# A change to a kernel

A Trainium2 kernel in raw Bass for eight cores. Each change is traced through the code before it is run; then its result is given, and at the end why.

## The inputs

From the reference program:

~~~python
D_MODEL = 1024
BATCH = 8
SEQ = 4096
DEPTH = 1
PLE_DIM = 256
MIX_WIDTH = D_MODEL
SSM_WIDTH = MIX_WIDTH // 2
POOL_WIDTH = MIX_WIDTH - SSM_WIDTH
SSM_GROUP = 16
SSM_GROUPS = SSM_WIDTH // SSM_GROUP
SSM_STATE = 64
POOL_WINDOWS = (2, 4, 8, 16)
POOL_GROUPS = len(POOL_WINDOWS)
POOL_GROUP_WIDTH = POOL_WIDTH // POOL_GROUPS
POOL_PAD = max(POOL_WINDOWS)
D_FF = 2816
FFN_RES = 0.5
EPS = 1e-6
DT_MIN = 1e-3
DT_MAX = 1e-1
def setup_inputs(seed: int = 0) -> dict:
    key = jax.random.key(seed)
    ks = iter(jax.random.split(key, 48))
    f32 = jnp.float32
    def nrm(shape, scale):
        return jax.random.normal(next(ks), shape, f32) * scale
    def gain(shape):
        return 1.0 + nrm(shape, 0.02)
    x = nrm((BATCH, SEQ, D_MODEL), 1.0)
    p = nrm((DEPTH, BATCH, SEQ, PLE_DIM), 1.0)
    ffn1_norm = gain((DEPTH, D_MODEL))
    ffn1_w1 = nrm((DEPTH, D_MODEL, D_FF), D_MODEL ** -0.5)
    ffn1_w3 = nrm((DEPTH, D_MODEL, D_FF), D_MODEL ** -0.5)
    ffn1_w2 = nrm((DEPTH, D_FF, D_MODEL), D_FF ** -0.5)
    mix_norm = gain((DEPTH, D_MODEL))
    w_in = nrm((DEPTH, D_MODEL, MIX_WIDTH), D_MODEL ** -0.5)
    a_re = -0.5 + nrm((DEPTH, SSM_GROUPS, SSM_STATE), 0.01)
    a_im = math.pi * jnp.arange(SSM_STATE, dtype=f32)[None, None, :] + nrm((DEPTH, SSM_GROUPS, SSM_STATE), 0.01)
    log_dt = jax.random.uniform(next(ks), (DEPTH, SSM_GROUPS), f32, math.log(DT_MIN), math.log(DT_MAX))
    b_re = nrm((DEPTH, SSM_GROUPS, SSM_STATE, SSM_GROUP), (2 * SSM_GROUP) ** -0.5)
    b_im = nrm((DEPTH, SSM_GROUPS, SSM_STATE, SSM_GROUP), (2 * SSM_GROUP) ** -0.5)
    c_re = nrm((DEPTH, SSM_GROUPS, SSM_GROUP, SSM_STATE), (2 * SSM_STATE) ** -0.5)
    c_im = nrm((DEPTH, SSM_GROUPS, SSM_GROUP, SSM_STATE), (2 * SSM_STATE) ** -0.5)
    d_skip = nrm((DEPTH, SSM_WIDTH), 1.0)
    w_glu = nrm((DEPTH, SSM_WIDTH, SSM_WIDTH), SSM_WIDTH ** -0.5)
    b_glu = nrm((DEPTH, SSM_WIDTH), 0.01)
    w_pool = nrm((DEPTH, POOL_GROUPS, POOL_GROUP_WIDTH, POOL_GROUP_WIDTH), POOL_GROUP_WIDTH ** -0.5)
    pool_scale = gain((DEPTH, POOL_WIDTH))
    ssm_out_norm = gain((DEPTH, SSM_WIDTH))
    pool_out_norm = gain((DEPTH, POOL_WIDTH))
    w_out = nrm((DEPTH, MIX_WIDTH, D_MODEL), MIX_WIDTH ** -0.5)
    ffn2_norm = gain((DEPTH, D_MODEL))
    ffn2_w1 = nrm((DEPTH, D_MODEL, D_FF), D_MODEL ** -0.5)
    ffn2_w3 = nrm((DEPTH, D_MODEL, D_FF), D_MODEL ** -0.5)
    ffn2_w2 = nrm((DEPTH, D_FF, D_MODEL), D_FF ** -0.5)
    ple_gate_norm = gain((DEPTH, D_MODEL))
    w_ple_gate = nrm((DEPTH, D_MODEL, D_MODEL), D_MODEL ** -0.5)
    w_ple_proj = nrm((DEPTH, PLE_DIM, D_MODEL), PLE_DIM ** -0.5)
    ple_norm = gain((DEPTH, D_MODEL))
    final_norm = gain((D_MODEL,))
    return {'x': x, 'p': p,
            'ffn1_norm': ffn1_norm, 'ffn1_w1': ffn1_w1, 'ffn1_w3': ffn1_w3, 'ffn1_w2': ffn1_w2,
            'mix_norm': mix_norm, 'w_in': w_in,
            'a_re': a_re, 'a_im': a_im, 'log_dt': log_dt, 'b_re': b_re, 'b_im': b_im,
            'c_re': c_re, 'c_im': c_im, 'd_skip': d_skip, 'w_glu': w_glu, 'b_glu': b_glu,
            'w_pool': w_pool, 'pool_scale': pool_scale,
            'ssm_out_norm': ssm_out_norm, 'pool_out_norm': pool_out_norm, 'w_out': w_out,
            'ffn2_norm': ffn2_norm, 'ffn2_w1': ffn2_w1, 'ffn2_w3': ffn2_w3, 'ffn2_w2': ffn2_w2,
            'ple_gate_norm': ple_gate_norm, 'w_ple_gate': w_ple_gate, 'w_ple_proj': w_ple_proj,
            'ple_norm': ple_norm, 'final_norm': final_norm}
~~~

## The kernel

This version passes the check below. Parts that the changes do not touch are left out, as marked.

~~~python
import math
from contextlib import ExitStack
import numpy as np
import concourse.bass as bass
import concourse.mybir as mybir
from concourse.bass_utils import run_bass_kernel_spmd
F32 = mybir.dt.float32
BF16 = mybir.dt.bfloat16
I32 = mybir.dt.int32
AF = mybir.ActivationFunctionType
ALU = mybir.AluOpType
D = 1024
SEQ = 4096
W = 512
# ... lines 15 to 36 left out
BPOS = {n: i for i, n in enumerate(BLOCKS)}
def build_program(n_win=NWIN):
    nc = bass.Bass("TRN2", target_bir_lowering=False, dynamic_dma_scratch_size=4096)
    def din(name, shape, dt=F32):
        return nc.dram_tensor(name, list(shape), dt, kind="ExternalInput").ap()
    x = din("x", [NWIN, 128, 8, W])
    pin = din("p", [NWIN, 128, 2, W])
    wpack = din("wpack", [len(BLOCKS), 128, 2, HALF])
    wpool_d = din("wpool", [128, 512])
    cols_d = din("cols", [128, 64])
    dcol_d = din("dcol", [128, 32])
    s5a_d = din("s5a", [128, 3, 16])
    s5b_d = din("s5b", [128, 2, 16, 16])
    s5c_d = din("s5c", [128, 2, 16, 16])
    ident_d = din("ident", [128, 128])
    cmask_d = din("cmask", [128, 128])
    pcorr_d = din("pcorr", [128, 4, 16])
    out = nc.dram_tensor("out", [NWIN, 128, 8, W], F32, kind="ExternalOutput").ap()
    scratch = nc.dram_tensor("wscratch", [len(BLOCKS), 128, SLOT], BF16, kind="Internal").ap()
    ffns = [(0, 1), (1, 1)]
    for i in range(n_win):
        ffns.append((i, 2))
# ... lines 59 to 70 stand in the diff
        rm_nr[("mix", w)] = len(rm_nr) + 1
        hm_nr[("mix", w)] = 8 * len(hm_nr)
        number(*[("P", w, mt) for mt in range(4)])
        number(*[("Z", w, s) for s in range(8)])
        number(("U", w, 0), ("U", w, 1))
        number(*[("V", w, q4) for q4 in range(4)])
    def number_x(xw):
        number_sum(("x", xw))
        rf_nr[("x", xw)] = len(rf_nr) + 1
    def number_embed(v):
        number(*[("E", v, mt) for mt in range(8)])
        number_sum(("e", v))
    def number_ple_norm(v):
        number_sum(("ple", v))
        rm_nr[("ple", v)] = len(rm_nr) + 1
        hm_nr[("gate", v)] = 8 * len(hm_nr)
    def number_fin(v):
        number_sum(("fin", v))
        rm_nr[("fin", v)] = len(rm_nr) + 1
    def number_back(w, v=None):
# ... lines 91 to 106 left out
        number_sum(("f2", w))
        rf_nr[("f2", w)] = len(rf_nr) + 1
    LAST = n_win - 1
# ... lines 110 to 131 left out
    def phase(f, w, side):
        n0 = len(loads)
# ... lines 134 to 139 left out
        phases.append((f, w, range(n0, len(loads))))
# ... lines 141 to 151 left out
    load_nr = {key: n for n, key in enumerate(loads)}
    direct = [key for key in loads[0:19]] + [("win_pool", 0), ("win_ssm", 0)]
    direct_nr = {key: b for b, key in enumerate(direct)}
    slot_level, level = {}, [0] * NSLOT
    for n, key in enumerate(loads):
        if key not in direct_nr:
            level[n % NSLOT] += 16
        slot_level[key] = level[n % NSLOT]
    with ExitStack() as st:
        def sb(name, shape, dt):
            return st.enter_context(nc.sbuf_tensor("sb_" + name, list(shape), dt))
        def sem(name):
            return st.enter_context(nc.semaphore(name))
# ... lines 165 to 182 left out
        sqF = sb("sqF", [128, 8, W], BF16)
# ... lines 184 to 213 left out
        sqM = hnM
# ... lines 215 to 227 left out
        sm = vpf[:, 0:640].rearrange("p (a c) -> p a c", a=40)
        smi = vpf[:, 640:656].bitcast(I32)
        pw = vpf[:, 656:944].rearrange("p (k r g) -> p k r g", k=9, r=2)
        bbar = vpf[:, 944:1456].rearrange("p (a g c) -> p a g c", a=2, g=16)
        TE = vpf[:, 1456:1968].rearrange("p (c g) -> p c g", g=16)
        plf = pooled[:].rearrange("p a b -> p (a b)").bitcast(F32)
        s5b = plf[:, 0:512].rearrange("p (a g c) -> p a g c", a=2, g=16)
        s5c = plf[:, 512:1024].rearrange("p (a g c) -> p a g c", a=2, g=16)
        gtmp = Uf[:, 0:128]
        are, aim, ldt = s5a[:, 0, :], s5a[:, 1, :], s5a[:, 2, :]
        def S(i):
            return sm[:, i, :]
        f_full = sem("f_full")
        silu_done = sem("silu_done")
        hid_done = sem("hid_done")
        d_done = sem("d_done")
        d_sq = sem("d_sq")
        hnF_ready = sem("hnF_ready")
# ... lines 246 to 251 stand in the diff
        rt_M = sem("rt_M")
        rt_E = sem("rt_E")
        const_in = sem("const_in")
        const_ok = sem("const_ok")
        wpool_in = sem("wpool_in")
        p_in = sem("p_in")
        w_cast = [sem("w_cast%d" % b) for b in range(len(BLOCKS))]
        w_in = [sem("w_in%d" % s) for s in range(NSLOT)]
        stage_in = [sem("stage_in%d" % t) for t in range(3)]
        cast_done = sem("cast_done")
        x_back = [sem("x_back%d" % k) for k in range(8)]
        out_done = [sem("out_done%d" % k) for k in range(8)]
        xr_in = [sem("xr_in%d" % s) for s in range(4)]
        x_sq = sem("x_sq")
        pro_act = sem("pro_act")
        pro_dve = sem("pro_dve")
        rt_ready = sem("rt_ready")
        dve_step = sem("dve_step")
# ... lines 270 to 279 left out
        o_sq = sem("o_sq")
# ... lines 281 to 285 left out
        def bank(key):
            return psum[:, 4 + tiles[key] % 3, :]
        def bankb(key):
            return psb[:, 4 + tiles[key] % 3, :]
        def full(key):
            return m_full, tiles[key] + 1
        def freed(key):
            return m_free[tiles[key] % 3], tiles[key] // 3 + 1
        def sum_full(key):
            return s_full, sums[key] + 1
        def up_bank(m, second):
            return psum[:, 2 * (m % 2) + second, :]
        def dn_bank(dt_):
            return psum[:, dt_ % 4, :]
        def up_full(q, m, second):
            return f_full, 52 * q + 2 * m + second + 1
        def dn_full(q, dt_):
            return f_full, 52 * q + 44 + dt_ + 1
# ... lines 304 to 307 left out
                return cast_done, 2 * direct_nr[key] + 2
            return w_in[load_nr[key] % NSLOT], slot_level[key]
        def used_up(key):
            name, w = key
            if name[0] == "f":
                q = fq[(w, int(name[1]))]
                return up_full(q, 2 * int(name[5:]) + 1, 1) if name[3:5] == "up" else dn_full(q, int(name[5:]))
            last = {"win_ssm": ("Z", w, 7), "win_pool": ("P", w, 3), "glu": ("G", w, 3), "wout0": ("O", w, 3), "wout1": ("O", w, 7),
                    "gate0": ("g", w, 3), "gate1": ("g", w, 7), "proj": ("E", w, 7)}
            return full(last[name])
        @block.tensor
        def tensor_program(pe):
            def begin(key):
                t = tiles[key]
                if t >= 3:
                    pe.wait_ge(m_free[t % 3], t // 3)
            def begin_sum(key):
                if sums[key] > 0:
# ... lines 326 to 331 stand in the diff
                ins.then_inc(m_full, 1)
            def ffn(w, f, side):
                q = fq[(w, f)]
                for m in range(NM):
                    next(side, None)
                    blk = ("f%d_up%d" % (f, m // 2), w)
                    if m % 2 == 0:
                        pe.wait_ge(*loaded(blk))
                    for second in range(2):
                        if m >= 2:
                            pe.wait_ge(hid_done, NM * q + m - 1)
                        elif q > 0:
                            pe.wait_ge(d_done, 8 * (q - 1) + 4 + 2 * m + second + 1)
                        for k in range(8):
                            if m == 0 and second == 0:
                                pe.wait_ge(hnF_ready, 8 * q + k + 1)
                            o = (((m % 2) * 2 + second) * 8 + k) * 128
                            ins = pe.matmul(up_bank(m, second), lhsT=slot_of(blk)[:, o:o + 128], rhs=hnF[:, k, :], start=k == 0, stop=k == 7)
                        ins.then_inc(f_full, 1)
                for dt_ in range(8):
                    next(side, None)
                    blk = ("f%d_dn%d" % (f, dt_), w)
                    pe.wait_ge(*loaded(blk))
                    if dt_ == 0:
                        pe.wait_ge(silu_done, NM * q + 21)
                    elif dt_ >= 4:
                        pe.wait_ge(d_done, 8 * q + dt_ - 3)
                    for k in range(NM):
                        if dt_ == 0 and k >= 20:
                            pe.wait_ge(hid_done, NM * q + k + 1)
                        ins = pe.matmul(dn_bank(dt_), lhsT=slot_of(blk)[:, k * 128:(k + 1) * 128], rhs=hid[:, k, :], start=k == 0, stop=k == NM - 1)
                    ins.then_inc(f_full, 1)
                for _ in side:
# ... lines 365 to 382 left out
            def turn(w, kc):
                if kc == 0:
                    for qq in range(4):
                        pe.wait_ge(*freed(("Y", w, qq)))
                key = ("T", w, kc)
                begin(key)
                for t in range(8):
                    for ph in range(2):
                        hp = slice(ph * 64, ph * 64 + 64)
                        ins = pe.transpose(bankb(key)[hp, t * 64:(t + 1) * 64], Y2[hp, t, kc * 64:(kc + 1) * 64], identb[hp, hp])
                ins.then_inc(m_full, 1)
            def pool_out(w, gi):
                if gi == 0:
                    if w == 0:
                        pe.wait_ge(wpool_in, 16)
                    pe.wait_ge(pool_ready, w + 1)
                key = ("W", w, gi)
                begin(key)
                pe.matmul(bank(key), lhsT=wpool[:, gi * 128:(gi + 1) * 128], rhs=pooled[:, gi, :], start=True, stop=True).then_inc(m_full, 1)
            def sum_pool_out(w):
                begin_sum(("pool", w))
                for k in range(4):
                    pe.wait_ge(*freed(("W", w, k)))
# ... lines 406 to 416 stand in the diff
                    pe.wait_ge(*loaded(blk))
                if m == 0:
                    pe.wait_ge(hnM_ready, hm_nr[("gate", v)] + 8)
                begin(("g", v, m))
                product(("g", v, m), lambda k: slot_of(blk)[:, ((m % 4) * 8 + k) * 128:((m % 4) * 8 + k + 1) * 128], hnM, 8)
            def sum_fin(v):
                begin_sum(("fin", v))
                for k in range(8):
                    pe.wait_ge(fin_sq, 8 * v + k + 1)
                    ins = add_up(sqF, k, 8)
                ins.then_inc(s_full, 1)
            def ssm_gate(w, mt):
                if mt == 0:
                    pe.wait_ge(*loaded(("glu", w)))
                    for kc in range(4):
                        pe.wait_ge(*freed(("T", w, kc)))
                begin(("G", w, mt))
                product(("G", w, mt), lambda k: slot_of(("glu", w))[:, (mt * 4 + k) * 128:(mt * 4 + k + 1) * 128], ysb, 4)
            def sum_ssm(w):
                begin_sum(("ssm", w))
                for k in range(4):
                    pe.wait_ge(yg_sq, 4 * w + k + 1)
                    ins = add_up(sqM, k, 4)
                ins.then_inc(s_full, 1)
            def mix_out(w, m):
                blk = ("wout%d" % (m // 4), w)
                if m % 4 == 0:
                    pe.wait_ge(*loaded(blk))
                if m == 0:
                    pe.wait_ge(yn, 8 * w + 8)
# ... lines 447 to 463 stand in the diff
                key = ("Z", w, s)
                begin(key)
                for k in range(8):
                    ins = pe.matmul(bank(key)[0:64, :], lhsT=hnM[:, k, s:W:8], rhs=slot_of(("win_ssm", w))[:, k * 512:(k + 1) * 512], start=k == 0, stop=k == 7)
                ins.then_inc(m_full, 1)
            def chunk_in(w, gb):
                if gb == 0:
                    for s in range(8):
                        pe.wait_ge(*freed(("Z", w, s)))
                key = ("U", w, gb)
                begin(key)
                for gg in range(16):
                    g = gb * 16 + gg
                    ins = pe.transpose(bankb(key)[:, gg * 64:(gg + 1) * 64], Z2f[:, g * 128:(g + 1) * 128], identb[0:64, 0:64])
                ins.then_inc(m_full, 1)
            def chunk_state(w, q4):
                if q4 == 0:
                    if w == 0:
                        pe.wait_ge(rt_ready, 32)
                        for g in (29, 30, 31):
                            pe.wait_ge(*freed(("PT", g)))
                    for gb in range(2):
                        pe.wait_ge(*freed(("U", w, gb)))
                key = ("V", w, q4)
                begin(key)
                ri = q4 // 2
                for half in range(2):
                    for g8 in range(8):
                        g = half * 16 + (q4 % 2) * 8 + g8
                        ins = pe.matmul(bank(key)[half * 64:(half + 1) * 64, g8 * 64:(g8 + 1) * 64], lhsT=PT[:, g, ri * 64:(ri + 1) * 64],
                                        rhs=U[:, g, :], start=True, stop=True)
                ins.then_inc(m_full, 1)
            def pool_in(w, mt):
                if mt == 0:
                    pe.wait_ge(*loaded(("win_pool", w)))
                    pe.wait_ge(hnM_ready, hm_nr[("mix", w)] + 8)
# ... lines 500 to 505 stand in the diff
                    ins = add_up(sqF, k, 8)
                ins.then_inc(s_full, 1)
            def embed(v, mt):
                if mt == 0:
                    pe.wait_ge(p_in, 16 * (v + 1))
                    pe.wait_ge(*loaded(("proj", v)))
# ... lines 512 to 522 stand in the diff
                sum_x(1)
                yield
                yield
                pe.wait_ge(pro_dve, 4)
                for g in range(32):
                    gp = g % 16
                    hs = slice((g // 16) * 64, (g // 16) * 64 + 64)
                    key = ("PT", g)
                    begin(key)
                    pe.transpose(bank(key)[:, 0:64], Pr[hs, gp, :], ident[hs, hs])
                    pe.transpose(bank(key)[:, 64:128], Pi[hs, gp, :], ident[hs, hs]).then_inc(m_full, 1)
                    if g % 6 == 5 or g == 31:
                        yield
                yield
                yield
                pe.wait_ge(pro_dve, 5)
                for g in range(32):
                    gp = g % 16
                    hs = slice((g // 16) * 64, (g // 16) * 64 + 64)
# ... lines 542 to 547 left out
            def front_back(w):
# ... lines 549 to 573 left out
                for _ in range(4):
# ... lines 575 to 607 left out
            def front(i):
                w, xw = i + 1, i + 2
# ... lines 610 to 612 left out
                for _ in range(3):
# ... lines 614 to 635 left out
                sum_x(xw)
# ... lines 637 to 689 left out
            def last_embeds():
# ... lines 691 to 703 left out
                for _ in range(3):
# ... lines 705 to 707 left out
                for _ in range(3):
# ... lines 709 to 729 left out
        def scalar_program(act):
            def square(dst, src, sem_):
                act.activation(out=dst, in_=src, func=AF.Square, bias=0.0, scale=1.0).then_inc(sem_, 1)
            def root(key, dst, sem_, inv_n):
# ... lines 734 to 736 left out
                act.wait_ge(s_free, sums[key] + 1)
                act.activation(out=dst[:], in_=dst[:], func=AF.Exp, bias=0.0, scale=-0.5).then_inc(sem_, 1)
                nc.scalar.preload_act_table_set("silu_and_others")
            def read_out(key, dst, src):
                act.wait_ge(*full(key))
                act.copy(out=dst, in_=src).then_inc(m_free[tiles[key] % 3], 1)
            def ffn(w, f, side):
                q = fq[(w, f)]
# ... lines 745 to 750 left out
                for dt_ in range(8):
                    next(side, None)
                    act.wait_ge(d_done, 8 * q + dt_ + 1)
                    square(sqF[:, dt_, :], hT[:, w % 2, dt_, :], d_sq)
                for _ in side:
                    pass
            def gelu_sq(w, qq):
                act.wait_ge(*full(("Y", w, qq)))
                if qq >= 2:
                    act.wait_ge(*freed(("Y", w, qq - 2)))
# ... lines 761 to 765 left out
            def pool_scaled(w, gi):
# ... lines 767 to 769 left out
                act.activation(out=sqF[:, gi, :], in_=bank(key), func=AF.Square, bias=0.0, scale=pscw[:, gi:gi + 1]).then_inc(m_free[tiles[key] % 3], 1)
            def ple_tanh(v, m):
# ... lines 772 to 775 left out
                act.activation(out=tb[:, m % 4, :], in_=bank(key), func=AF.Tanh, bias=0.0, scale=0.5).then_inc(m_free[tiles[key] % 3], 1)
            def fin_square(v, m):
                act.wait_ge(e_added, 8 * v + m + 1)
                square(sqF[:, m, :], hT[:, v % 2, m, :], fin_sq)
            def ssm_tanh(w, mt):
                key = ("G", w, mt)
                act.wait_ge(*full(key))
                act.activation(out=tb[:, mt, :], in_=bank(key), func=AF.Tanh, bias=bglu2[:, mt:mt + 1], scale=0.25).then_inc(m_free[tiles[key] % 3], 1)
            def ssm_square(w, k):
                act.wait_ge(yg, 4 * w + k + 1)
                square(sqM[:, k, :], yf[:, k, :], yg_sq)
            def out_square(w, m):
                act.wait_ge(*freed(("O", w, m)))
                square(sqM[:, m, :], hT[:, w % 2, m, :], o_sq)
# ... lines 790 to 793 left out
            def reload(xw, *ks):
                for k in ks:
                    if xw >= 2:
                        act.wait_ge(out_done[k], 16 * (xw - 1))
                    act.dma_start(out=hT[:, xw % 2, k, :], in_=x[xw, :, k, :]).then_inc(x_back[k], 16)
            def embed(v, mt):
                key = ("E", v, mt)
                act.wait_ge(*full(key))
                act.activation(out=e_bf[:, mt, :], in_=bank(key), func=AF.Copy, bias=0.0, scale=ple2[:, mt:mt + 1])
                square(sqF[:, mt, :], bank(key), m_free[tiles[key] % 3])
# ... lines 804 to 827 left out
            def x_square(k):
                act.wait_ge(xr_in[k % 4], 16 * (1 + k // 4))
                square(sqF[:, k, :], xr[:, k % 4, :], x_sq)
# ... lines 831 to 853 left out
            def front_back(w):
                root(("mix", w), rstdM, rt_M, 1.0 / D)
# ... lines 856 to 887 left out
                for _ in range(4):
# ... lines 889 to 927 left out
                root(("f2", w), rstdF, rt_F, 1.0 / D)
            def front(i):
                w, xw = i + 1, i + 2
                yield
                root(("mix", w), rstdM, rt_M, 1.0 / D)
                for _ in range(4):
# ... lines 934 to 955 left out
                root(("x", xw), rstdF, rt_F, 1.0 / D)
# ... lines 957 to 963 left out
            def back(w):
# ... lines 965 to 969 left out
                root(("ple", v), rstdM, rt_M, 1.0 / D)
# ... lines 971 to 985 left out
                act.wait_ge(*freed(("Y", w, 2)))
                act.wait_ge(*freed(("Y", w, 3)))
# ... lines 988 to 1043 left out
                root(("f2", w), rstdF, rt_F, 1.0 / D)
# ... lines 1045 to 1047 left out
            def last_embeds():
                v = LAST - 1
                root(("ple", v), rstdM, rt_M, 1.0 / D)
# ... lines 1051 to 1099 left out
            for k in range(8):
                act.wait_ge(x_back[k], 16)
                square(sqF[:, k, :], hT[:, 0, k, :], x_sq)
# ... lines 1103 to 1112 left out
            root(("ple", LAST), rstdM, rt_M, 1.0 / D)
# ... lines 1114 to 1117 left out
            for m in range(4, 8):
                fin_square(LAST, m)
            root(("fin", LAST), rstdM, rt_M, 1.0 / D)
            store(LAST, *range(8))
            for k in range(8):
                act.wait_ge(out_done[k], 16 * n_win)
        @block.vector
        def vector_program(dve):
            steps = [0]
            def step(ins):
                steps[0] += 1
                ins.then_inc(dve_step, 1)
                dve.wait_ge(dve_step, steps[0])
            def tt(o, a, b, op):
                return dve.tensor_tensor(out=o, in0=a, in1=b, op=op)
            def ts(o, a, s1, s2, op0, op1=None):
                if s2 is None:
                    return dve.tensor_scalar(out=o, in0=a, scalar1=s1, scalar2=None, op0=op0)
# ... lines 1136 to 1141 stand in the diff
                    next(side, None)
                    dve.wait_ge(silu_done, NM * q + m + 1)
                    dve.wait_ge(*up_full(q, m, 1))
                    tt(hid[:, m, :], silu_t[:, m % 2, :], up_bank(m, 1), ALU.mult).then_inc(hid_done, 1)
                for dt_ in range(8):
                    next(side, None)
                    dve.wait_ge(*dn_full(q, dt_))
                    if f == 1:
# ... lines 1150 to 1155 stand in the diff
                dve.wait_ge(pro_act, 5)
                angle(0.25)
                dve.wait_ge(pro_act, 6)
                a_r, a_i = pw[:, 1, 0, :], pw[:, 1, 1, :]
                step(tt(a_r, S(3), S(5), ALU.mult))
                step(tt(a_i, S(3), S(4), ALU.mult))
                step(dve.memset(pw[:, 0, 0, :], 1.0))
                step(dve.memset(pw[:, 0, 1, :], 0.0))
                yield
                def mul2(o, a, b, c, d, op):
                    step(tt(S(6), a, b, ALU.mult))
                    step(tt(S(7), c, d, ALU.mult))
                    step(tt(o, S(6), S(7), op))
                for k in range(2, 9):
                    pr, pi_, qr, qi = pw[:, k - 1, 0, :], pw[:, k - 1, 1, :], pw[:, k, 0, :], pw[:, k, 1, :]
                    mul2(qr, pr, a_r, pi_, a_i, ALU.subtract)
                    mul2(qi, pr, a_i, pi_, a_r, ALU.add)
                    if k % 3 == 2:
                        yield
                mul2(S(6), are, are, aim, aim, ALU.add)
                step(dve.reciprocal(out=S(8), in_=S(6)))
                step(ts(S(9), a_r, -1.0, None, ALU.add))
                mul2(S(6), S(9), are, a_i, aim, ALU.add)
# ... lines 1179 to 1183 left out
                mul2(S(6), p8r, p8r, p8i, p8i, ALU.add)
# ... lines 1185 to 1192 left out
                for L in (1, 2, 4, 8, 16, 32):
# ... lines 1194 to 1202 left out
                    step(tt(di, di, TE[:, 0:L, :], ALU.add))
# ... lines 1204 to 1208 left out
                def cmul(o_r, o_i, xr_, xi_, yr, yi, t):
# ... lines 1210 to 1214 left out
                    return tt(o_i, o_i, t, ALU.add)
# ... lines 1216 to 1239 left out
                for g4 in range(4):
# ... lines 1241 to 1248 left out
                    ins = tt(Pi[:, gs, :], Tc[2], Tc[3], ALU.add)
# ... lines 1250 to 1256 left out
                for g in range(32):
# ... lines 1258 to 1261 left out
                    tt(gtmp, bank(key)[:, 0:128], cmask[:], ALU.mult).then_inc(m_free[tiles[key] % 3], 1)
                    dve.wait_ge(*freed(key))
                    dve.scalar_tensor_tensor(out=RTt[:, g, :], in0=ident[:], scalar=dcol[:, g:g + 1], in1=gtmp,
                                             op0=ALU.mult, op1=ALU.add).then_inc(rt_ready, 1)
# ... lines 1266 to 1276 left out
            def gelu_cubic(w, qq):
# ... lines 1278 to 1280 left out
                dve.scalar_tensor_tensor(out=g1, in0=g1, scalar=1.0 / 0.044715, in1=bank(key), op0=ALU.add, op1=ALU.mult).then_inc(g_cubic, 1)
            def gelu_out(w, qq):
# ... lines 1283 to 1285 left out
                for gg in range(4):
                    ins = dve.scalar_tensor_tensor(out=yo[:, gg, :, :], in0=tb[:, 2 + qq % 2, gg * 128:(gg + 1) * 128].rearrange("p (t c) -> p t c", t=8),
                                                   scalar=1.0, in1=bank(key)[:, gg * 128:(gg + 1) * 128].rearrange("p (t c) -> p t c", t=8),
                                                   op0=ALU.add, op1=ALU.mult)
                ins.then_inc(m_free[tiles[key] % 3], 1)
            def turned(w, kc):
                key = ("T", w, kc)
                dve.wait_ge(*full(key))
                dve.tensor_copy(out=ysb[:, kc, :].rearrange("p (c t) -> p t c", t=8),
                                in_=bankb(key)[:, 0:512].rearrange("p (t c) -> p t c", t=8)).then_inc(m_free[tiles[key] % 3], 1)
            def gate_norm(v, *ks):
                if ks[0] == 0:
                    dve.wait_ge(rt_M, rm_nr[("ple", v)])
                for k in ks:
                    scaled(hnM[:, k, :], hT[:, v % 2, k, :], cols[:, C_GATE + k:C_GATE + k + 1], rstdM).then_inc(hnM_ready, 1)
            def gated(v, m):
                dve.wait_ge(*freed(("g", v, m)))
                dve.scalar_tensor_tensor(out=tb[:, m % 4, :], in0=tb[:, m % 4, :], scalar=1.0, in1=e_bf[:, m, :],
                                         op0=ALU.add, op1=ALU.mult).then_inc(eg, 1)
# ... lines 1305 to 1314 left out
            def ssm_gated(w, mt):
                if mt == 0:
                    dve.wait_ge(yn, 8 * w + 4)
                dve.wait_ge(*freed(("G", w, mt)))
                dve.scalar_tensor_tensor(out=yf[:, mt, :], in0=tb[:, mt, :], scalar=1.0, in1=ysb[:, mt, :],
                                         op0=ALU.add, op1=ALU.mult).then_inc(yg, 1)
# ... lines 1321 to 1324 left out
            def mixed_in(w, m):
# ... lines 1326 to 1328 left out
                tt(h, h, bank(key), ALU.add).then_inc(m_free[tiles[key] % 3], 1)
            def ffn2_norm(w, k):
                if k == 0:
                    dve.wait_ge(rt_F, rf_nr[("f2", w)])
                scaled(hnF[:, k, :], hT[:, w % 2, k, :], cols[:, C_FFN2 + k:C_FFN2 + k + 1], rstdF).then_inc(hnF_ready, 1)
            def mix_norm(w, *ks):
                if ks[0] == 0:
                    dve.wait_ge(rt_M, rm_nr[("mix", w)])
                for k in ks:
                    scaled(hnM[:, k, :], hT[:, w % 2, k, :], cols[:, C_MIX + k:C_MIX + k + 1], rstdM).then_inc(hnM_ready, 1)
            def x_norm(xw, k):
                if k == 0:
                    dve.wait_ge(rt_F, rf_nr[("x", xw)])
                dve.wait_ge(xr_in[k % 4], 16 * (4 * (xw - 1) + 3 + k // 4))
                scaled(hnF[:, k, :], xr[:, k % 4, :], cols[:, C_FFN1 + k:C_FFN1 + k + 1], rstdF).then_inc(hnF_ready, 1)
            def scan_in(w, part):
                if part == 0:
                    for q4 in range(4):
                        dve.wait_ge(*freed(("V", w, q4)))
                    tt(Wd[:, :, 0:16], Er, VV[:, :, 0:16], ALU.mult)
                    tt(tq1, Ei, VV[:, :, 16:32], ALU.mult)
                elif part == 1:
                    tt(Wd[:, :, 16:32], Er, VV[:, :, 16:32], ALU.mult)
                    step(tt(tq2, Ei, VV[:, :, 0:16], ALU.mult))
                else:
                    tt(Wd[:, :, 0:16], Wd[:, :, 0:16], tq1, ALU.subtract)
                    step(tt(Wd[:, :, 16:32], Wd[:, :, 16:32], tq2, ALU.add))
            def scan(r0, r1):
                if r0 == 0:
                    dve.tensor_copy(out=Sabf[:, :, 0], in_=Wc[:])
                for r in range(r0, r1):
                    gp = r % 16
                    ins = dve.tensor_tensor_scan(out=VV[:, :, r], data0=rho[:, gp:gp + 1].to_broadcast([128, 64]), data1=Wd[:, :, r],
                                                 initial=Wc[:, r:r + 1], op0=ALU.mult, op1=ALU.add)
                if r1 == 32:
                    step(ins)
            def scan_out(part):
                if part == 0:
                    tt(Wd[:, :, 0:16], Er, VV[:, :, 0:16], ALU.mult)
                    tt(tq1, Ei, VV[:, :, 16:32], ALU.mult)
                elif part == 1:
                    tt(Wd[:, :, 16:32], Er, VV[:, :, 16:32], ALU.mult)
                    step(tt(tq2, Ei, VV[:, :, 0:16], ALU.mult))
                elif part == 2:
                    tt(Wd[:, :, 0:16], Wd[:, :, 0:16], tq1, ALU.add)
# ... lines 1374 to 1377 left out
            def pool_sums(w, gi):
                wdw, v, L = POOLW[gi], vpool[:, gi, :], 528
                if gi == 0:
                    dve.wait_ge(hnM_ready, hm_nr[("mix", w)] + 8)
                    for mt in range(4):
                        dve.wait_ge(*freed(("P", w, mt)))
                    dve.wait_ge(halo, w + 1)
                step(tt(tA[:, 1:L], v[:, 1:L], v[:, 0:L - 1], ALU.add))
                cur = tA
                if wdw >= 4:
                    step(tt(tB[:, 3:L], tA[:, 3:L], tA[:, 1:L - 2], ALU.add))
                    cur = tB
                if wdw >= 8:
                    step(tt(tA[:, 7:L], tB[:, 7:L], tB[:, 3:L - 4], ALU.add))
                    cur = tA
                if wdw >= 16:
                    step(tt(tB[:, 15:L], tA[:, 15:L], tA[:, 7:L - 8], ALU.add))
                    cur = tB
                if w == 0:
                    step(tt(cur[:, 16:32], cur[:, 16:32], pcorr[:, gi, :], ALU.mult))
                ins = dve.scalar_tensor_tensor(out=pooled[:, gi, :], in0=v[:, 16:L], scalar=-float(wdw), in1=cur[:, 16:L], op0=ALU.mult, op1=ALU.add)
                if gi < 3:
                    step(ins)
                else:
                    ins.then_inc(pool_ready, 1)
# ... lines 1403 to 1408 stand in the diff
                mix_norm(w, 4, 5, 6, 7)
                yield
                yield
                for gi in range(4):
                    pool_sums(w, gi)
                    yield
                yield
                yield
                scan_in(w, 0)
                scan_in(w, 1)
                scan_in(w, 2)
                yield
                scan(0, 16)
                yield
                scan(16, 32)
                scan_out(0)
                yield
                scan_out(1)
# ... lines 1427 to 1437 left out
                turned(w, 0)
                turned(w, 1)
                yield
                turned(w, 2)
                turned(w, 3)
                yield
                pool_norm(w)
                yield
                ssm_gated(w, 0)
                ssm_gated(w, 1)
                yield
                ssm_gated(w, 2)
                ssm_gated(w, 3)
                yield
                yield
                yield
                ssm_norm(w)
                yield
# ... lines 1456 to 1468 stand in the diff
                yield
                mix_norm(w, 2, 3, 4)
                yield
                mix_norm(w, 5, 6, 7)
                yield
                yield
# ... lines 1475 to 1487 stand in the diff
                    yield
                for k in range(8):
                    x_norm(xw, k)
                    yield
# ... lines 1492 to 1497 stand in the diff
                yield
                gelu_out(w, 1)
                gelu_cubic(w, 2)
                gate_norm(v, 0, 1)
                yield
                gelu_out(w, 2)
                gelu_cubic(w, 3)
                gate_norm(v, 2, 3)
                yield
                gelu_out(w, 3)
                gate_norm(v, 4, 5)
                yield
                turned(w, 0)
                turned(w, 1)
                gate_norm(v, 6, 7)
                yield
                turned(w, 2)
                turned(w, 3)
                yield
                pool_norm(w)
                for m in (0, 2, 4, 6):
                    gated(v, m)
                    gated(v, m + 1)
                    yield
                yield
                ssm_gated(w, 0)
                ssm_gated(w, 1)
                yield
                ssm_gated(w, 2)
                ssm_gated(w, 3)
                yield
                finish(v, 0, 1, 2)
                yield
                ssm_norm(w)
                yield
                mixed_in(w, 0)
                mixed_in(w, 1)
                finish(v, 3, 4)
# ... lines 1536 to 1561 stand in the diff
                    gated(v, m)
                    gated(v, m + 1)
                    yield
                for _ in range(3):
                    yield
# ... lines 1567 to 1572 stand in the diff
            for gi, wdw in enumerate(POOLW):
                ts(pscw[:, gi:gi + 1], cols[:, C_PSCALE + gi:C_PSCALE + gi + 1], 1.0 / wdw, None, ALU.mult)
            ts(ssmn4, cols[:, C_SSMN:C_SSMN + 4], 0.25, None, ALU.mult)
            ts(bglu2, cols[:, C_BGLU:C_BGLU + 4], 0.5, None, ALU.mult)
            ts(ple2, cols[:, C_PLE:C_PLE + 8], 0.5, None, ALU.mult)
            dve.tensor_copy(out=identb[:], in_=ident[:]).then_inc(const_ok, 1)
            dve.wait_ge(pro_act, 1)
            step(tt(S(1), are, S(0), ALU.mult))
            tt(S(2), aim, S(0), ALU.mult).then_inc(pro_dve, 1)
            dve.wait_ge(pro_dve, 1)
            def angle(extra):
                step(ts(S(30), S(2), 1.0 / (2 * math.pi), 8.5 + extra, ALU.mult, ALU.add))
                step(dve.tensor_copy(out=smi, in_=S(30)))
                step(dve.tensor_copy(out=S(31), in_=smi))
                step(tt(S(30), S(30), S(31), ALU.subtract))
                step(ts(S(31), S(30), 0.0, None, ALU.is_lt))
                tt(S(30), S(30), S(31), ALU.add).then_inc(pro_dve, 1)
            angle(0.0)
            for k in range(8):
                if k == 0:
                    dve.wait_ge(rt_F, 1)
                scaled(hnF[:, k, :], hT[:, 0, k, :], cols[:, C_FFN1 + k:C_FFN1 + k + 1], rstdF).then_inc(hnF_ready, 1)
            ffn(0, 1, prologue())
            ffn(1, 1, front_back(0))
            for i in range(LAST - 1):
                ffn(i, 2, front(i))
# ... lines 1599 to 1604 stand in the diff
            finish(LAST, *range(8))
        @block.gpsimd
        def pool_program(pool):
            steps = [0]
            def step(ins):
                steps[0] += 1
                ins.then_inc(pool_step, 1)
                pool.wait_ge(pool_step, steps[0])
            def cast(*names):
                for name in names:
                    n, half = SIZE[name], SIZE[name] // 2
                    src = wpack[BPOS[name], :, :, 0:half]
                    dst = scratch[BPOS[name], :, 0:n].rearrange("p (a c) -> p a c", c=half)
                    pool.dma_start(out=dst, in_=src).then_inc(w_cast[BPOS[name]], 16)
            def add_embedding(v):
                for m in range(8):
                    t, h = tb[:, m % 4, :], hT[:, v % 2, m, :]
                    pool.wait_ge(eg, 8 * v + m + 1)
# ... lines 1623 to 1625 left out
                    pool.tensor_tensor(out=h, in0=h, in1=t, op=ALU.add).then_inc(e_added, 1)
            def load_p(v):
                pool.dma_start(out=pT[:], in_=pin[v]).then_inc(p_in, 16)
            def x_squares(xw):
                pool.wait_ge(*sum_full(("mix", xw - 1)))
                for k in range(8):
                    pool.wait_ge(xr_in[k % 4], 16 * (4 * (xw - 1) + 1 + k // 4))
                    pool.tensor_tensor(out=sqF[:, k, :], in0=xr[:, k % 4, :], in1=xr[:, k % 4, :], op=ALU.mult).then_inc(x_sq, 1)
# ... lines 1634 to 1649 left out
        def sync_program(sp):
            first = set()
            def load(key):
# ... lines 1653 to 1666 left out
                if name not in first:
                    first.add(name)
                    sp.wait_ge(w_cast[BPOS[name]], 16)
                sp.dma_start(out=wslots[:, n % NSLOT, 0:SIZE[name]], in_=scratch[BPOS[name], :, 0:SIZE[name]]).then_inc(w_in[n % NSLOT], 16)
            def ring(xw, r, *cs):
                for c in cs:
                    if r == 0 and c == 0 and xw > 1:
                        sp.wait_ge(*full(("O", xw - 2, 7)))
                    if r == 1 or r == 2:
                        sp.wait_ge(x_sq, 8 * xw + 4 * (r - 1) + c + 1)
                    if r == 3:
                        sp.wait_ge(hnF_ready, 8 * fq[(xw, 1)] + c + 1)
                    k = (r % 2) * 4 + c
                    sp.dma_start(out=xr[:, c, :], in_=x[xw, :, k, :]).then_inc(xr_in[c], 16)
            for dst, src in ((cols[:], cols_d), (dcol[:], dcol_d), (ident[:], ident_d), (cmask[:], cmask_d),
                             (pcorr[:], pcorr_d), (s5a[:], s5a_d), (s5b, s5b_d), (s5c, s5c_d)):
                sp.dma_start(out=dst, in_=src).then_inc(const_in, 16)
            for f, w, names in phases:
                xw = 1 if (f, w) == (1, 0) else w + 2 if f == 2 and w + 2 < n_win else None
                if f == 2 and xw is not None:
                    ring(xw, 0, 0, 1, 2, 3)
                for n in names:
# ... lines 1689 to 1693 left out
                    elif xw is not None:
                        if key[0][3:] == "up4":
                            ring(xw, 1, 0, 1, 2, 3)
                        elif key[0][3:] == "up6":
                            ring(xw, 2, 0, 1, 2, 3)
                        elif key[0][3:] in ("dn4", "dn5", "dn6", "dn7"):
                            ring(xw, 3, int(key[0][5:]) - 4)
    return nc
def _host_layout(inputs):
# ... lines 1703 to 1739 left out
    for gi, wdw in enumerate((2, 4, 8, 16)):
# ... lines 1741 to 1761 left out
    for nm, key in (("wout", "w_out"), ("gate", "w_ple_gate")):
# ... lines 1763 to 1792 left out
~~~

## The check

Each version is built for the chip and then run in the instruction-level simulator with its race detector on. The run must end, and the outputs must be finite and agree with the reference within bounds. A version can fail by a data race, a semaphore race, a deadlock, NaN or inf, wrong values, a read of memory that it has not written, or a refusal by the build. The simulator fills memory that was never written with NaN and refuses most reads of bytes that still belong to an earlier tile.

## Change 1, to the kernel above

~~~diff
--- before.py
+++ after.py
@@ -59,12 +59,14 @@
         if 1 <= i + 1 and i + 2 < n_win:
             ffns.append((i + 2, 1))
     fq = {key: q for q, key in enumerate(ffns)}
-    tiles, sums = {}, {}
+    tiles, sums, pair_nr = {}, {}, {}
     def number(*keys):
         for key in keys:
             tiles[key] = len(tiles)
     def number_sum(key):
         sums[key] = len(sums)
+        if key[0] in ("e", "f2") or (key[0] == "x" and key[1] > 1):
+            pair_nr[key] = 4 * len(pair_nr)
     rm_nr, rf_nr, hm_nr = {}, {}, {}
     def number_front(w):
         number_sum(("mix", w))
@@ -246,6 +248,8 @@
         hnM_ready = sem("hnM_ready")
         m_full = sem("m_full")
         m_free = [sem("m_free%d" % b) for b in range(3)]
+        pair_done = sem("pair_done")
+        ffn_pair = sem("ffn_pair")
         s_full = sem("s_full")
         s_free = sem("s_free")
         rt_F = sem("rt_F")
@@ -326,6 +330,13 @@
                     pe.wait_ge(s_free, sums[key])
             def add_up(src, k, n):
                 return pe.matmul(psum[:, 7, :], lhsT=onesb[:], rhs=src[:, k, :], start=k == 0, stop=k == n - 1)
+            def add_up_pairs(key, src, done, n0):
+                begin_sum(key)
+                for j in range(4):
+                    pe.wait_ge(done, n0 + j + 1)
+                    ins = add_up(src, 2 * j, 7)
+                    if j == 3:
+                        ins.then_inc(s_full, 1)
             def product(key, lhs, rhs, n):
                 for k in range(n):
                     ins = pe.matmul(bank(key), lhsT=lhs(k), rhs=rhs[:, k, :], start=k == 0, stop=k == n - 1)
@@ -406,11 +417,7 @@
                     ins = add_up(sqF, k, 4)
                 ins.then_inc(s_full, 1)
             def sum_ple(v):
-                begin_sum(("ple", v))
-                pe.wait_ge(d_sq, 8 * fq[(v, 2)] + 8)
-                for k in range(8):
-                    ins = add_up(sqF, k, 8)
-                ins.then_inc(s_full, 1)
+                add_up_pairs(("ple", v), sqF, ffn_pair, 4 * fq[(v, 2)])
             def ple_gate(v, m):
                 blk = ("gate%d" % (m // 4), v)
                 if m % 4 == 0:
@@ -447,17 +454,9 @@
                 begin(("O", w, m))
                 product(("O", w, m), lambda k: slot_of(blk)[:, ((m % 4) * 8 + k) * 128:((m % 4) * 8 + k + 1) * 128], yT, 8)
             def sum_mixed(w):
-                begin_sum(("f2", w))
-                for k in range(8):
-                    pe.wait_ge(o_sq, 8 * w + k + 1)
-                    ins = add_up(sqM, k, 8)
-                ins.then_inc(s_full, 1)
+                add_up_pairs(("f2", w), sqM, pair_done, pair_nr[("f2", w)])
             def sum_mix(w):
-                begin_sum(("mix", w))
-                pe.wait_ge(d_sq, 8 * fq[(w, 1)] + 8)
-                for k in range(8):
-                    ins = add_up(sqF, k, 8)
-                ins.then_inc(s_full, 1)
+                add_up_pairs(("mix", w), sqF, ffn_pair, 4 * fq[(w, 1)])
             def ssm_in(w, s):
                 if s == 0:
                     pe.wait_ge(*loaded(("win_ssm", w)))
@@ -500,6 +499,9 @@
                 begin(("P", w, mt))
                 product(("P", w, mt), lambda k: slot_of(("win_pool", w))[:, (mt * 8 + k) * 128:(mt * 8 + k + 1) * 128], hnM, 8)
             def sum_x(xw):
+                if xw > 1:
+                    add_up_pairs(("x", xw), sqF, pair_done, pair_nr[("x", xw)])
+                    return
                 begin_sum(("x", xw))
                 for k in range(8):
                     pe.wait_ge(x_sq, 8 * xw + k + 1)
@@ -512,11 +514,7 @@
                 begin(("E", v, mt))
                 product(("E", v, mt), lambda k: slot_of(("proj", v))[:, (mt * 2 + k) * 128:(mt * 2 + k + 1) * 128], pT, 2)
             def sum_embed(v):
-                begin_sum(("e", v))
-                for mt in range(8):
-                    pe.wait_ge(*freed(("E", v, mt)))
-                    ins = add_up(sqF, mt, 8)
-                ins.then_inc(s_full, 1)
+                add_up_pairs(("e", v), sqF, pair_done, pair_nr[("e", v)])
             def prologue():
                 for _ in range(10):
                     yield
@@ -1136,6 +1134,21 @@
                 return dve.tensor_scalar(out=o, in0=a, scalar1=s1, scalar2=s2, op0=op0, op1=op1)
             def scaled(dst, src, gain, rstd):
                 return dve.scalar_tensor_tensor(out=dst, in0=src, scalar=gain, in1=rstd[:], op0=ALU.mult, op1=ALU.mult)
+            def add_pair(src, j, done):
+                tt(src[:, 2 * j, :], src[:, 2 * j, :], src[:, 2 * j + 1, :], ALU.add).then_inc(done, 1)
+            def last_pair(w, f):
+                dve.wait_ge(d_sq, 8 * fq[(w, f)] + 8)
+                add_pair(sqF, 3, ffn_pair)
+            def embed_pair(v, j):
+                dve.wait_ge(*freed(("E", v, 2 * j)))
+                dve.wait_ge(*freed(("E", v, 2 * j + 1)))
+                add_pair(sqF, j, pair_done)
+            def out_pair(w, j):
+                dve.wait_ge(o_sq, 8 * w + 2 * j + 2)
+                add_pair(sqM, j, pair_done)
+            def x_pair(xw, j):
+                dve.wait_ge(x_sq, 8 * xw + 2 * j + 2)
+                add_pair(sqF, j, pair_done)
             def ffn(w, f, side):
                 q = fq[(w, f)]
                 for m in range(NM):
@@ -1150,6 +1163,9 @@
                         dve.wait_ge(x_back[dt_], 16 * (w + 1))
                     h = hT[:, w % 2, dt_, :]
                     dve.scalar_tensor_tensor(out=h, in0=dn_bank(dt_), scalar=0.5, in1=h, op0=ALU.mult, op1=ALU.add).then_inc(d_done, 1)
+                    if dt_ in (2, 4, 6):
+                        dve.wait_ge(d_sq, 8 * q + dt_)
+                        add_pair(sqF, dt_ // 2 - 1, ffn_pair)
                 for _ in side:
                     pass
             def prologue():
@@ -1403,6 +1419,7 @@
                     dve.wait_ge(pool_ready, w + 1)
                     dve.tensor_copy(out=vpool[:, :, 0:16], in_=vpool[:, :, 512:528]).then_inc(halo, 1)
             def front_back(w):
+                last_pair(w, 1)
                 yield
                 mix_norm(w, 0, 1, 2, 3)
                 yield
@@ -1456,13 +1473,18 @@
                 for m in (0, 2, 4):
                     mixed_in(w, m)
                     mixed_in(w, m + 1)
+                    if m > 0:
+                        out_pair(w, m // 2 - 1)
                     yield
                 mixed_in(w, 6)
                 mixed_in(w, 7)
+                out_pair(w, 2)
+                out_pair(w, 3)
                 for k in range(8):
                     ffn2_norm(w, k)
             def front(i):
                 w, xw = i + 1, i + 2
+                last_pair(w, 1)
                 yield
                 yield
                 mix_norm(w, 0, 1)
@@ -1475,13 +1497,18 @@
                 for gi in range(4):
                     pool_sums(w, gi)
                     yield
-                yield
-                yield
+                for j in (0, 2):
+                    x_pair(xw, j)
+                    x_pair(xw, j + 1)
+                    yield
                 for part in range(3):
                     scan_in(w, part)
-                    yield
-                for r0, r1 in ((0, 11), (11, 22), (22, 32)):
+                    if part == 2:
+                        embed_pair(i, 0)
+                    yield
+                for j, (r0, r1) in enumerate(((0, 11), (11, 22), (22, 32))):
                     scan(r0, r1)
+                    embed_pair(i, j + 1)
                     yield
                 for part in range(4):
                     scan_out(part)
@@ -1492,6 +1519,7 @@
             def back(w):
                 v = w - 1
                 gelu_cubic(w, 0)
+                last_pair(v, 2)
                 yield
                 gelu_out(w, 0)
                 gelu_cubic(w, 1)
@@ -1536,26 +1564,34 @@
                 yield
                 mixed_in(w, 2)
                 mixed_in(w, 3)
+                out_pair(w, 0)
                 finish(v, 5, 6)
                 yield
                 mixed_in(w, 4)
                 mixed_in(w, 5)
+                out_pair(w, 1)
                 finish(v, 7)
                 yield
                 mixed_in(w, 6)
                 mixed_in(w, 7)
-                yield
-                for _ in range(2):
-                    yield
+                out_pair(w, 2)
+                yield
+                out_pair(w, 3)
+                yield
+                yield
                 for k in range(8):
                     ffn2_norm(w, k)
                     yield
             def last_embeds():
                 v = LAST - 1
+                last_pair(v, 2)
                 yield
                 for k in (0, 2, 4, 6):
                     gate_norm(v, k, k + 1)
-                    yield
+                    if k > 0:
+                        embed_pair(v, k // 2 - 1)
+                    yield
+                embed_pair(v, 3)
                 yield
                 yield
                 for m in (0, 2, 4, 6):
@@ -1567,6 +1603,12 @@
                 finish(v, 0, 1, 2, 3)
                 yield
                 finish(v, 4, 5, 6, 7)
+                yield
+                yield
+                yield
+                for j in range(4):
+                    embed_pair(v + 1, j)
+                    yield
             dve.memset(Wc[:], 0.0)
             dve.wait_ge(const_in, 128)
             dve.memset(onesb[:], 1.0)
@@ -1599,6 +1641,7 @@
                 ffn(i + 2, 1, back(i + 1))
             ffn(LAST - 1, 2, front_back(LAST))
             ffn(LAST, 2, last_embeds())
+            last_pair(LAST, 2)
             gate_norm(LAST, *range(8))
             for m in range(8):
                 gated(LAST, m)
~~~

### Trace

**Step 1. The diff, hunk by hunk.**
- Numbering: `pair_nr` gives a base of 4·n to each "e", "f2" and "x" (window above 1) sum.
- Two semaphores: `pair_done`, `ffn_pair`.
- PE: `add_up_pairs` reads slices 0, 2, 4, 6 into bank 7; `sum_ple`, `sum_mixed`, `sum_mix`, `sum_x` (xw > 1) and `sum_embed` use it.
- Vector: `add_pair` adds slice 2j+1 into slice 2j, in place, in `sqF` or `sqM` (which is `hnM`).
- Vector `ffn`: pairs 0 to 2 at dt_ 2, 4, 6; pair 3 in `last_pair`, called in `front_back`, `front`, `back`, `last_embeds` and after the last ffn.
- Vector `front`, `back`, `front_back`, `last_embeds`: x, embed and out pairs, with some yields replaced.

**Step 2. PSUM flags.** `add_up(src, 2 * j, 7)` has `start=k == 0`, true at j=0, and `stop=k == n - 1`, 6 == 6, true at j=3. Slices 0, 2, 4, 6 are read, so all eight squares enter once each. The bank is 7, guarded as before by `begin_sum`. The increment is on the last matmul.

**Step 3. Operand legality.** `tt` takes two bf16 SBUF inputs over the same partitions and writes bf16 to SBUF. The output is exactly in0, not a shifted overlap. Neither input is PSUM. Rounding a pair sum to bf16 is a relative error of at most about 0.4 % on one of four terms per partition, averaged over 512 pair sums before a root. That is comparable to the rounding of the bf16 squares already used.

**Step 4. `ffn_pair` counts.** The ffn order is (0,1), (1,1), (0,2), (2,1), ..., (LAST-1,2), (LAST,2). q=0 gives 3 in its tail; `front_back(0)` opens with `last_pair(0, 1)`, giving 4. `sum_mix(0)` waits 4·0+1 to 4. q=1 gives 7, then `front(0)` has w=1 and `last_pair(1, 1)`: 8. q=2 is (0,2): 11, and `back(1)` has v=0: 12. q=3 is (2,1): 15, and `front(1)` has w=2: 16. At the end `front_back(LAST)` closes (LAST,1), `last_embeds` closes (LAST-1,2), and the explicit `last_pair(LAST, 2)` closes the last. Every q gets four increments from one engine in order, before the next q's.

**Step 5. Tail waits.** At dt_=2 the vector waits `d_sq` 8q+2, squares 0 and 1, whose `d_done` it has already given. dt_=6 waits 8q+6 for pair 2, slices 4 and 5. `last_pair` waits 8q+8. Does ACT wait for something later on the vector there? Its tail loop is side step, `d_done`, square; the side steps at that point are left out, so only the printed part closes.

**Step 6. `pair_done` order.** The right-hand side `4 * len(pair_nr)` is evaluated before insertion, so bases are 0, 4, 8. The vector issues f2(0) in `front_back(0)`; then x(2), e(0), f2(1); then x(3), e(1), f2(2); at the end f2(LAST), e(LAST-1), e(LAST). Numbering order is in left-out lines, but `sums` follows PE order through `begin_sum`. Within one `front`, x squares follow the mix sum directly in `sqF` (`pool.wait_ge(*sum_full(("mix", xw - 1)))`), so x before e fits. The single incrementing engine makes each wait unambiguous.

**Step 7. Overwrite of `sqF`.** Can the next writer reach slice 2j or 2j+1 while an add runs? The sum matmul waits for each pair's completion increment, so `s_full` covers all four adds. The Pool squares wait on the mix sum's `s_full`. Embed squares wait `full(E)`, and the Trainium skill's tensor-engine page says matmuls complete in program order; an E matmul issued after the x sum therefore implies it. Tail squares wait `d_done`, which follows down matmuls behind the earlier sums. This is the same protection as before, with the adds nested inside it.

**Step 8. Sources of the pairs.** x: `x_sq` is 8 for window 0, 16 after window 1, and 8·xw+2j+2 covers slices 2j and 2j+1 for Pool's squares; xw=2, j=0 waits 18, j=3 waits 24. Embed: both `freed` waits name the tiles whose last ACT instruction is the square that increments `m_free`. Out: `o_sq` 8w+2j+2, from `square(sqM[:, m, :], ..., o_sq)`.

**Step 9. `sqM` is `hnM`.** Does a later vector write to `hnM` overtake the add? `mix_norm` and `gate_norm` wait on `rt_M` of a sum that PE issues after the f2 sum, which waited for the pairs. Closed by `dve.wait_ge(rt_M, rm_nr[...])`.

**Step 10. Deadlock in `front`.** Counting vector yields: mix_norm at steps 2 to 4, pool_sums 6 to 9, x pairs 10 and 11, scan_in 12 to 14 with embed pair 0 at 14, pairs 1 to 3 at 15 to 17, scan_out 18 to 21, x_norm from 22. The x pairs at 11 need xr slices 4 to 7, loaded by `ring(xw, 1, ...)` after "up4", the block of m=8. That ring waits only Pool squares 0 to 3. Pool waits the mix sum, whose last pair came at step 0. No cycle with hid: PE needs hid[m-2], so PE and ACT may run two steps ahead of a blocked vector, which leaves room for the E tiles. PE's `sum_x` must sit at step 11 or later; its place is left out, but it precedes the embeds and follows 22 lines of front work.

**Step 11. Deadlock in `back` and at the ends.** In `back`, `gelu_cubic(w, 0)` precedes `last_pair(v, 2)`; were PE to issue `sum_ple` ahead of Y 0, they would block each other. Those PE lines are left out. Out pairs fall at steps 17 to 20 and ffn2_norm starts at 22, as before, since the three yields remain three. In `front_back`, out pairs 2 and 3 stand where `ffn2_norm` already waited for the whole chain in that step; the pair waits are weaker. In `last_embeds` the new pairs for LAST fall at steps 18 to 21, before the tail squares at dt_ 0.

**Step 12. Weighing.** No printed line shows a race, a wrong count or a missing add. The riskiest new access is the in-place add on `sqF` between Pool's or ACT's squares and the PE sum; it is closed by `pe.wait_ge(done, n0 + j + 1)` with the source waits of step 8. What remains is a possible deadlock from unseen PE placement of `sum_x`, `sum_ple` or `sum_mixed`. The preserved step counts suggest the vector side was fitted to them. Forecast: a pass, with a deadlock as the main alternative.

Verdict before the run: it passes the check (chance of passing: 79 in 100).

### Result

The version passed the check. It also gave the right result on a Trainium2 chip.

## Why change 1 passed

A near version failed with a data race:

~~~text
RaceCondition: Single-core race (core 0)
READ(sb_hnM) without proper synchronization with prior op WRITE(sb_hnM) which is DVE instruction #523, but this READ is only synchronized with DVE instructions through #521.
Prior Instruction I-20042 : DVE TensorTensor out=[dt.bfloat16@sb_hnM_set+1024:[[4096, 128], [1, 512]]] in=[dt.bfloat16@sb_hnM_set+1024:[[4096, 128], [1, 512]], dt.bfloat16@sb_hnM_set+1536:[[4096, 128], [1, 512]]] op=AluOpType.add  update:S[pair_done]++1
[cut]
~~~

From that version to this one (the hunks that bear on the fault; 3 others are left out):

~~~diff
--- before.py
+++ after.py
@@ -66,5 +66,5 @@
     def number_sum(key):
         sums[key] = len(sums)
-        if key[0] in ("mix", "ple", "e", "f2") or (key[0] == "x" and key[1] > 1):
+        if key[0] in ("e", "f2") or (key[0] == "x" and key[1] > 1):
             pair_nr[key] = 4 * len(pair_nr)
     rm_nr, rf_nr, hm_nr = {}, {}, {}
@@ -250,4 +250,5 @@
         m_free = [sem("m_free%d" % b) for b in range(3)]
         pair_done = sem("pair_done")
+        ffn_pair = sem("ffn_pair")
         s_full = sem("s_full")
         s_free = sem("s_free")
@@ -330,8 +331,8 @@
             def add_up(src, k, n):
                 return pe.matmul(psum[:, 7, :], lhsT=onesb[:], rhs=src[:, k, :], start=k == 0, stop=k == n - 1)
-            def add_up_pairs(key, src):
+            def add_up_pairs(key, src, done, n0):
                 begin_sum(key)
                 for j in range(4):
-                    pe.wait_ge(pair_done, pair_nr[key] + j + 1)
+                    pe.wait_ge(done, n0 + j + 1)
                     ins = add_up(src, 2 * j, 7)
                     if j == 3:
@@ -454,7 +455,7 @@
                 product(("O", w, m), lambda k: slot_of(blk)[:, ((m % 4) * 8 + k) * 128:((m % 4) * 8 + k + 1) * 128], yT, 8)
             def sum_mixed(w):
-                add_up_pairs(("f2", w), sqM)
+                add_up_pairs(("f2", w), sqM, pair_done, pair_nr[("f2", w)])
             def sum_mix(w):
-                add_up_pairs(("mix", w), sqF)
+                add_up_pairs(("mix", w), sqF, ffn_pair, 4 * fq[(w, 1)])
             def ssm_in(w, s):
                 if s == 0:
@@ -1134,19 +1135,19 @@
             def scaled(dst, src, gain, rstd):
                 return dve.scalar_tensor_tensor(out=dst, in0=src, scalar=gain, in1=rstd[:], op0=ALU.mult, op1=ALU.mult)
-            def add_pair(src, j):
-                tt(src[:, 2 * j, :], src[:, 2 * j, :], src[:, 2 * j + 1, :], ALU.add).then_inc(pair_done, 1)
+            def add_pair(src, j, done):
+                tt(src[:, 2 * j, :], src[:, 2 * j, :], src[:, 2 * j + 1, :], ALU.add).then_inc(done, 1)
             def last_pair(w, f):
                 dve.wait_ge(d_sq, 8 * fq[(w, f)] + 8)
-                add_pair(sqF, 3)
+                add_pair(sqF, 3, ffn_pair)
             def embed_pair(v, j):
                 dve.wait_ge(*freed(("E", v, 2 * j)))
                 dve.wait_ge(*freed(("E", v, 2 * j + 1)))
-                add_pair(sqF, j)
+                add_pair(sqF, j, pair_done)
             def out_pair(w, j):
                 dve.wait_ge(o_sq, 8 * w + 2 * j + 2)
-                add_pair(sqM, j)
+                add_pair(sqM, j, pair_done)
             def x_pair(xw, j):
                 dve.wait_ge(x_sq, 8 * xw + 2 * j + 2)
-                add_pair(sqF, j)
+                add_pair(sqF, j, pair_done)
             def ffn(w, f, side):
                 q = fq[(w, f)]
@@ -1165,5 +1166,5 @@
                     if dt_ in (2, 4, 6):
                         dve.wait_ge(d_sq, 8 * q + dt_)
-                        add_pair(sqF, dt_ // 2 - 1)
+                        add_pair(sqF, dt_ // 2 - 1, ffn_pair)
                 for _ in side:
                     pass
~~~

The place most likely to break is the count behind `pe.wait_ge(done, n0 + j + 1)`. It proves pair j finished only if the vector engine increments that semaphore in the order in which the bases are numbered.

`front_back` is a side program, and `next(side, None)` also runs inside the tail `for dt_ in range(8)`. Its 21 printed `yield`s before the `mixed_in` loop put `out_pair(w, 0)` in the 23rd step at the earliest, past the 22 up steps, and any `yield` in the left-out lines puts it later. With two or more there, at least one `sqF` add at `if dt_ in (2, 4, 6)` comes before `out_pair(w, 1)`. The repair bears this out, since its printed hunks only move the ffn adds to a semaphore of their own.

With one semaphore, those tail adds raised `pair_done` while PE counted the f2 pairs. The message fits: the write is the add at `sb_hnM_set+1024`, slices 2 and 3, so `out_pair(w, 1)`, with `update:S[pair_done]++1`. The read was ordered only through #521, not #523. The read is likely `add_up(src, 2 * j, 7)` in `sum_mixed`; the message does not name it, nor the window.

Here the tail and `last_pair` adds count on `ffn_pair`, so on each semaphore the increments follow the numbering. The rule comes from the code: a count identifies an add only if every earlier increment belongs to an earlier-numbered pair. The chip's right result is for this version; no chip run of the near version is shown.

The trace in hindsight. Steps 4 and 6 decided it, by counting `ffn_pair` and `pair_done` separately in the vector engine's issue order. Recounted, their sequences hold, as do the step numbers of 10 and 11. 

Step 6's reason that a "single incrementing engine makes each wait unambiguous" is not enough alone: the near version also had one incrementing engine. The order listed beside it is what carries the step. The trace never saw that tail adds can fall among the `out_pair` adds.

Steps 5, 6, 7, 9, 10 and 11 rested partly on left-out lines. The result settles the deadlock doubts of 5, 10 and 11, and the placement of `sum_x`, `sum_ple` and `sum_mixed`, for the simulated program and the chip run.

To carry over. When several sums share one completion semaphore, write out the producer's issue order, including side-program steps that run into an ffn tail, and check that it equals the order in which the wait bases are numbered.
